# A change to a kernel

A Trainium2 kernel in Tile for eight cores. Each change is traced through the code before it is run; then its result is given, and at the end why.

## The inputs

From the reference program:

~~~python
D_MODEL = 1024
BATCH = 1
SEQ = 128
DEPTH = 1
DEC_BATCH = 1
DEC_SEQ = 512
PAST_LEN = 128
GRID_W = 64
FFT_GROUPS = 4
FFT_GC = 128
FFT_W = FFT_GROUPS * FFT_GC
SGU_GROUPS = 4
SGU_GC = 128
SGU_W = SGU_GROUPS * SGU_GC
SGU_CHUNK = 128
GLA_H = 4
GLA_DK = 128
GLA_DV = 256
GLA_LR = 16
GLA_GATE_NORM = 16.0
GLA_CHUNK = 64
D_FF = 2816
N_BRANCH = 3
N_ADA = 6
LN_EPS = 1e-5
SPLITS = [FFT_W, SGU_W, SGU_W, GLA_H * GLA_DK, GLA_H * GLA_DK, GLA_H * GLA_DV, GLA_H * GLA_DV, 2 * GLA_LR, N_BRANCH * D_MODEL]
D_IN = sum(SPLITS)
kernel_name = "hybrid_fourier_sgu_gla_diffusion_step"
_first_inputs = setup_float32
_narrow_inputs = setup_float32
~~~

The reference program's inputs, by name, type and shape, before any split over the cores:

~~~text
x_prompt: bfloat16 [1, 128, 1024]
x_sample: bfloat16 [1, 512, 1024]
state_gla: bfloat16 [1, 1, 2, 4, 128, 256]
c: bfloat16 [1, 1024]
c_ctx: bfloat16 [1024]
w_in: bfloat16 [1, 1024, 7712]
b_merge: bfloat16 [1, 3, 1024]
w_fft_out: bfloat16 [1, 512, 1024]
sgu_g: bfloat16 [1, 512]
sgu_ws: bfloat16 [1, 4, 128, 128]
sgu_b: bfloat16 [1, 4, 128]
w_sgu_out: bfloat16 [1, 512, 1024]
gla_w2: bfloat16 [1, 2, 16, 512]
gla_b: bfloat16 [1, 2, 512]
gla_norm_g: bfloat16 [1, 256]
w_gla_out: bfloat16 [1, 1024, 1024]
w_o: bfloat16 [1, 1024, 1024]
ln1_g: bfloat16 [1, 1024]
ln1_b: bfloat16 [1, 1024]
w_ada: bfloat16 [1, 1024, 6144]
b_ada: bfloat16 [1, 6144]
w_up: bfloat16 [1, 1024, 5632]
w_dw: bfloat16 [1, 3, 3, 2816]
b_dw: bfloat16 [1, 2816]
w_down: bfloat16 [1, 2816, 1024]
ln2_g: bfloat16 [1, 1024]
ln2_b: bfloat16 [1, 1024]
~~~

## The kernel

This version passes the check below. Parts that the changes do not touch are left out, as marked.

~~~python
import numpy as np
import concourse.bass as bass
from concourse import mybir
ALL = ("core_a", "core_b", "hbm")
PAIR = ("core_a", "core_b")
G8 = [list(range(8))]
BF = mybir.dt.bfloat16
F32 = mybir.dt.float32
A = mybir.AluOpType
ACT = mybir.ActivationFunctionType
EPS = 1e-5
ALPHA = 2.0 ** 0.25
I32 = mybir.dt.int32
def input_shard_spec():
    return {
        "sgu_ws": (None, PAIR, None, None),
        "sgu_b": (None, PAIR, None),
        "sgu_g": (None, ALL),
        "gla_w2": (None, None, None, PAIR),
        "gla_b": (None, None, PAIR),
        "gla_norm_g": (None, "hbm"),
        "state_gla": (None, None, None, PAIR, None, "hbm"),
# ... lines 23 to 66 left out
def kernel(tc, ins, outs):
# ... lines 68 to 70 left out
    class Ordered:
        def __init__(self, eng):
            self.eng = eng
        def __getattr__(self, name):
            f = getattr(self.eng, name)
            def call(*a, **k):
                return tc.keep_in_program_order(f(*a, **k))
            return call
    v_, s_, g_, t_ = [Ordered(e) for e in (nc.vector, nc.scalar, nc.gpsimd, nc.tensor)]
# ... lines 80 to 85 left out
    oh_d = nc.inline_tensor(oh_np.astype(b16), name="c_oh")
    xp = ins["x_prompt"]
    xs = ins["x_sample"]
    w_in = ins["w_in"]
    w_ada = ins["w_ada"]
    with tc.sbuf_pool(name="sb", bufs=1) as sb, tc.psum_pool(name="ps", bufs=1) as ps:
        share = dict(
            xt="R10a", rsv="R10a", xn="R10b", ocr="R10b", yr="R10b", hT="R10c", part="R10c",
            dft="R8a", dg="R8a", afr="R5c", h2r0="R5c", ubr="R5d", h2r1="R5d",
            eP0="E0", gel0="E0", eP1="E1", gel1="E1", eN0="E2", gel2="E2", eN1="E3", act0="E3", qT="E4", act1="E4", kT="E5", act2="E5", sm0="sm0", tr="E8", ors="E8", rc="E9", mT="E9", fT="E6", afs="E6", o2="E7", ubs="E7",
            w_g0="R2h", w_os0="R2h", w_g1="R2i", w_os1="R2i", w_r="R2j", gb10="R2j", w_f="R2k", gb11="R2k",
            ada1="R4a", ap_="R4a",
            W0="R5a", x1="R5a", W1="R5b", tt="R5b",
            w_q="R2a", xn2="R2a", w_k="R2b", yo="R2b", m1="R2c", rg="R2d", m2="R2d",
            sp="R2e", m3="R2e", junk="R2f", xlo="R2f", S0="R2g", xhi="R2g",
        )
        def T(shape, dt, name):
            return sb.tile(shape, dt, name=name, tag=share.get(name, name))
        def big(name):
            return ps.tile([128, 1024], F32, tag="big", bufs=2, name=name)
        def sm(name, dt=F32):
            return ps.tile([128, 512] if dt == F32 else [128, 1024], dt, tag="sm", bufs=4, name=name)
        pid = nc.sync.partition_id()
        pair = pid // 2
        half = pid % 2
        def act(out, in_, func, **k):
            return s_.activation(out, in_, func, **k)
        flight = []
        def nosync(r, prev):
            tc.add_manual_dep(r.ins, prev.ins.name, mybir.DependencyInfo(mybir.DependencyClass.NoSync, mybir.DependencyReason.DATA), reason="order")
            return r
        def ld(dst, src, after=None):
            r = nc.sync.dma_start(out=dst, in_=src)
            n = dst.dtype_size() if hasattr(dst, "dtype_size") else 2
            row = dst.shape[-1] * n
            tot = n
            for e in dst.shape:
                tot *= e
            est = tot / (330.0 if row >= 512 else 180.0) / 1000.0
            dep, ahead = None, 0.0
            for prev, e in reversed(flight):
                if ahead >= 3.6:
                    dep = prev
                    break
                ahead += e
            for d in (dep, after):
                if d is not None:
                    tc.add_manual_dep(
                        r.ins, d.ins.name,
                        mybir.DependencyInfo(mybir.DependencyClass.Sync, mybir.DependencyReason.DATA), reason="load order")
            flight.append((r, est))
            return r
        def wcols(dst, w, col, n, k0=0, k1=8):
            ld(dst, w[0, 128 * k0:128 * k1, bass.ds(col, n)].rearrange("(k p) c -> p k c", p=128))
        crow = T([16, 128], BF, "crow")
        nc.scalar.dma_start(out=crow[0:8, :], in_=ins["c"][0, :].rearrange("(k p) -> k p", p=128))
        nc.scalar.dma_start(out=crow[8:16, :], in_=ins["c_ctx"][:].rearrange("(k p) -> k p", p=128))
        cst = T([128, 8, 128], BF, "cst")
        nc.scalar.dma_start(out=cst[:], in_=cc_d[:, :, :])
        ident = cst[:, 0, :]
        ada1 = T([128, 8, 256], BF, "ada1")
        nc.sync.dma_start(out=ada1[:], in_=w_ada[0, :, bass.ds(pid * 256, 256)].rearrange("(k p) c -> p k c", p=128))
        brow = T([6, 128], BF, "brow")
        xt = T([128, 5, 1024], BF, "xt")
        for i in range(5):
            src = xs[0, 128 * i:128 * i + 128, :] if i < 4 else xp[0, :, :]
            (nc.scalar if i % 2 else nc.sync).dma_start(out=xt[:, i, :], in_=src)
        nc.sync.dma_start(out=brow[0:2, :], in_=ins["b_ada"][0, bass.ds(pid * 256, 256)].rearrange("(q p) -> q p", p=128))
        nc.sync.dma_start(out=brow[2:6, :], in_=ins["b_ada"][0, bass.ds(pid * 512 + 2048, 512)].rearrange("(q p) -> q p", p=128))
        vrow = T([4, 128], BF, "vrow")
        nc.gpsimd.dma_start(out=vrow[0:3, :], in_=ins["b_merge"][0, :, :])
        nc.gpsimd.dma_start(out=vrow[3:4, :], in_=ins["gla_norm_g"][:, :])
        w_ulr = T([128, 8, 96], BF, "w_ulr")
        ld(w_ulr[:, :, 64:96], w_in[0, :, 4608:4640].rearrange("(k p) c -> p k c", p=128))
        wcols(w_ulr[:, :, 0:64], w_in, pid * 64 + 512, 64)
        w2t = T([128, 256], BF, "w2t")
        g_.memset(w2t[64:128, :], 0.0)
        nc.gpsimd.dma_start(out=w2t[64:80, 0:128], in_=ins["gla_w2"][0, 0, :, :])
        nc.gpsimd.dma_start(out=w2t[80:96, 128:256], in_=ins["gla_w2"][0, 1, :, :])
        nc.gpsimd.dma_start(out=w2t[96:97, :], in_=ins["gla_b"][0, :, :].rearrange("(o d) k -> o (d k)", o=1))
        w_k = T([128, 8, 128], BF, "w_k")
        wcols(w_k[:], w_in, pair * 128 + 2048, 128)
        w_vv = T([128, 8, 192], BF, "w_vv")
        wcols(w_vv[:, :, 64:192], w_in, pid * 128 + 2560, 128)
# ... lines 170 to 176 left out
        w_f = T([128, 8, 128], BF, "w_f")
# ... lines 178 to 180 left out
        wsg = T([128, 128], BF, "wsg")
# ... lines 182 to 190 left out
        wdr = T([10, 352], BF, "wdr")
# ... lines 192 to 208 left out
        for nm, t, j in (("w_sgu_out", w_so, 4), ("w_fft_out", w_fo, 4), ("w_gla_out", w_go, 8)):
# ... lines 210 to 215 left out
        CT = (128, 128, 96)
# ... lines 217 to 221 left out
        v_.memset(mhalf[:], -0.5)
        def rsqrt_act(dst, var):
            act(dst, var, ACT.Abs_reciprocal_sqrt, bias=eps_t[0:var.shape[0], :])
        def rsqrt_pool(dst, src, pre=1.0):
            v_.tensor_scalar(dst, src, pre, EPS, A.mult, A.add)
            g_.tensor_tensor(dst, dst, mhalf[:, 0:dst.shape[1]], A.pow)
        def wide(name, use_big=False):
            if use_big:
                return [(big(name), 0, 640)]
            return [(sm(name + "a"), 0, 512), (sm(name + "b"), 512, 640)]
        def part_of(p, a, b):
            for t, c0, c1 in p:
                if c0 <= a and b <= c1:
                    return t[:, a - c0:b - c0]
            raise AssertionError
        def each(p, f):
            for t, c0, c1 in p:
                f(t[:, 0:c1 - c0], slice(c0, c1))
        def send(col, d, s, sem, **kw):
            inc = col.remote_dma_broadcast_einops(d, s, remote_sem=sem, **kw)
            tc.keep_in_program_order(col.last_trigger)
            return inc
        def exchange(pairs, stream=None, **kw):
            with tc.collective(replica_groups=G8, shared_outs=[d for d, _ in pairs], sems=len(pairs), stream=stream) as col:
                for (d, s), sem in zip(pairs, col.sems):
                    inc = send(col, d, s, sem, **kw)
                    col.wait_inc(sem, inc, acquire=[d])
        ce = T([16, 128], F32, "ce")
        act(ce[:], crow[:], ACT.Tanh, scale=0.5)
# ... lines 251 to 262 left out
        def mods_mm(adat, nq, name):
            pm = sm("pm_" + name)
            pmv = pm[:, 0:2 * nq].rearrange("p (q c) -> p q c", c=2)
            for q in range(nq):
                for k in range(8):
                    t_.matmul(pmv[:, q, :], lhsT=adat[:, k, 128 * q:128 * q + 128], rhs=cview[:, k, :], start=(k == 0), stop=(k == 7))
            return pmv
        def mods_add(pmv, nq, boff, name):
            mo = T([128, nq, 2], F32, "mo_" + name)
            v_.tensor_tensor(mo[:], pmv, bT[:, boff:boff + nq].unsqueeze(2).to_broadcast([128, nq, 2]), A.add)
            return mo
# ... lines 274 to 278 left out
        sm0 = T([128, 2], F32, "sm0")
        junk = T([128, 1024], BF, "junk")
        def stat0(i):
            for h in range(2):
                v_.bn_stats(st0[:, i, h, :], xt[:, i, 512 * h:512 * h + 512])
            v_.bn_aggr(mv0[:, i, :], st0[:, i].rearrange("p a b -> p (a b)"))
# ... lines 285 to 287 left out
        vecT = T([128, 4], F32, "vecT")
# ... lines 289 to 297 left out
        def neg(i):
            v_.scalar_tensor_tensor(nb0[:, i:i + 1], mv0[:, i, 0:1], -1.0, rs0[:, i:i + 1], A.mult, A.mult)
        def norm_act(i):
            act(xn[:, i, :], xt[:, i, :], ACT.Identity, scale=rs0[:, i:i + 1], bias=nb0[:, i:i + 1])
        def norm_dve(i):
            v_.tensor_scalar(xn[:, i, :], xt[:, i, :], mv0[:, i, 0:1], rs0[:, i:i + 1], A.subtract, A.mult)
# ... lines 304 to 322 left out
        v_.tensor_scalar_add(sc1[:], rm1[:, 8:16, :], 1.0)
        def pmm(p, w, n, k0, k1):
            for k in range(k0, k1):
                for a, b in ((0, 512), (512, 640)):
                    t_.matmul(part_of(p, a, b)[0:n, :], lhsT=w[:, k, :], rhs=hT[:, k, a:b], start=(k == 0), stop=(k == 7))
        def proj(name, w, n=128, use_big=False):
            p = wide(name, use_big)
            pmm(p, w, n, 0, 8)
            return p
        def busy(n):
            pw_ = sm("pw_")
            for _ in range(n):
                t_.matmul(pw_[:, 0:512], lhsT=ident, rhs=cst[:, 0:4, :].rearrange("p a b -> p (a b)"), start=True, stop=True)
# ... lines 336 to 351 left out
        v_.tensor_copy(ul[0:96, :], p_u[0:96, 0:640])
        kT = T([128, 640], BF, "kT")
        v_.tensor_copy(kT[:], p_k[:, 0:640])
        vvg = T([128, 5, 192], BF, "vvg")
        vv = vvg[:, :, 64:192]
        def vproj(b):
            p_v = sm("p_v%d" % b)
            n = 2 if b < 2 else 1
            for i in range(2 * b, 2 * b + n):
                for k in range(8):
                    t_.matmul(p_v[:, 192 * (i % 2):192 * (i % 2) + 192], lhsT=hT[:, k, 128 * i:128 * i + 128], rhs=w_vv[:, k, :], start=(k == 0), stop=(k == 7))
            v_.tensor_copy(vvg[:, 2 * b:2 * b + n, :], p_v[:, 0:192 * n].rearrange("p (t f) -> p t f", f=192))
        vproj(0)
        sp = T([128, 5, 256], BF, "sp")
        pz = big("pz")
        pz4 = sm("pz4")
        for i in range(5):
            o = pz[:, 256 * i:256 * i + 256] if i < 4 else pz4[:, 0:256]
            t_.matmul(o, lhsT=ul[64:97, 128 * i:128 * i + 128], rhs=w2t[64:97, :], start=True, stop=True)
        act(sp[:, 0:4, :], pz[:].rearrange("p (i f) -> p i f", i=4), ACT.Softplus, scale=-1.0)
        act(sp[:, 4, :], pz4[:, 0:256], ACT.Softplus, scale=-1.0)
        vproj(1)
        pG, eN, eP, dec, kg = [], [], [], [], []
        for d in range(2):
            pG.append(big("pG%d" % d))
            for i in range(5):
                t_.matmul(pG[d][:, 128 * i:128 * i + 128], lhsT=sp[:, i, 128 * d:128 * d + 128], rhs=cst[:, 1 + d, :], start=True, stop=True)
            eN.append(T([128, 640], BF, "eN%d" % d))
            eP.append(T([128, 640], BF, "eP%d" % d))
# ... lines 381 to 400 left out
        qT = T([128, 640], BF, "qT")
        each(p_q, lambda p, sl: act(qT[:, sl], p, ACT.Copy, scale=128.0 ** -0.5))
        S = [T([128, 10, 128], BF, "S%d" % d) for d in range(2)]
        W = [T([128, 10, 128], F32, "W%d" % d) for d in range(2)]
# ... lines 405 to 419 left out
        def state(d, c, pc):
            if d == 0:
                act(S[d][:, c, :], W[d][:, pc, :], ACT.Copy, scale=dec[d][:, pc:pc + 1])
            else:
                g_.tensor_scalar(S[d][:, c, :], W[d][:, pc, :], dec[d][:, pc:pc + 1], 0.0, A.mult, A.add)
        def scan(n):
            for d in range(2):
                c = n if d == 0 else 7 - n
                o = 512 * (c % 2) + 128 * (c // 2)
                u = pU[d][:, o:o + 128]
                if n == 0:
                    v_.tensor_tensor(W[d][:, c, :], u, s0[:, d, :], A.add)
                else:
                    pc = c - 1 if d == 0 else c + 1
                    state(d, c, pc)
                    v_.scalar_tensor_tensor(W[d][:, c, :], W[d][:, pc, :], dec[d][:, pc:pc + 1], u, A.mult, A.add)
        p_r = proj("p_r", w_r)
        for n in range(3):
            scan(n)
        tr = T([128, 640], BF, "tr")
        rc = T([128, 640], BF, "rc")
        rg = T([128, 640], F32, "rg")
        each(p_r, lambda p, sl: act(tr[:, sl], p, ACT.Tanh, scale=0.5))
        each(p_r, lambda p, sl: act(rc[:, sl], p, ACT.Copy))
        p_f = proj("p_f", w_f)
        qg, am = [], []
        for d in range(2):
            qg.append(T([128, 640], BF, "qg%d" % d))
            v_.tensor_mul(qg[d][:], qT[:], eP[d][:])
        def intra(d):
            pA = wide("pA%d" % d)
            for i in range(5):
                sl = slice(128 * i, 128 * i + 128)
                t_.matmul(part_of(pA, 128 * i, 128 * i + 128), lhsT=kg[d][:, sl], rhs=qg[d][:, sl], start=True, stop=True)
            return pA
        def mask(d, pA):
            a_ = T([128, 640], BF, "am%d" % d)
            each(pA, lambda p, sl: v_.tensor_tensor(
                a_[:, sl].rearrange("p (i c) -> p i c", c=128), p.rearrange("p (i c) -> p i c", c=128),
                cst[:, 3 + d, :].unsqueeze(1).to_broadcast([128, (sl.stop - sl.start) // 128, 128]), A.mult))
            am.append(a_)
        pA0 = intra(0)
        for n in range(3, 5):
            scan(n)
        fT = T([128, 640], BF, "fT")
        each(p_f, lambda p, sl: act(fT[:, sl], p, ACT.Copy))
        pA1 = intra(1)
        for n in range(5, 8):
            scan(n)
        mask(0, pA0)
        mask(1, pA1)
        for d in range(2):
            state(d, 9 if d == 0 else 8, 8 if d == 0 else 9)
        v_.scalar_tensor_tensor(rg[:], tr[:], 1.0, rc[:], A.add, A.mult)
        p_o = big("p_o")
        for i in range(5):
            sl = slice(128 * i, 128 * i + 128)
            mm = [(vv[:, i, :], am[0][:, sl], sl), (vv[:, i, :], am[1][:, sl], sl)]
            for c in (2 * i, 2 * i + 1):
                cl = slice(64 * c, 64 * c + 64)
                for d in range(2):
                    first = (c == (0 if d == 0 else 7)) if c < 8 else (c == (8 if d == 0 else 9))
                    if first and c >= 8:
                        continue
                    lt = s0[:, d, :] if first else S[d][:, c, :]
                    mm.append((lt, qg[d][:, cl], cl))
            for n, (lt, rh, osl) in enumerate(mm):
                t_.matmul(p_o[:, osl], lhsT=lt, rhs=rh, start=(n == 0), stop=(n == len(mm) - 1), skip_group_check=True)
        ocs = T([128, 640], BF, "ocs")
        CUT = ((0, 384), (384, 640))
        for c0, c1 in CUT:
            v_.scalar_tensor_tensor(ocs[:, c0:c1], p_o[:, c0:c1], vecT[:, 3:4], rg[:, c0:c1], A.mult, A.mult)
        o2 = T([128, 640], BF, "o2")
        act(o2[:], p_o[:, 0:640], ACT.Square)
        ocr = T([128, 8, 640], BF, "ocr")
        exchange([(ocr[:, :, c0:c1], ocs[:, c0:c1]) for c0, c1 in CUT], "o", repeat="R (p m) f -> S (R p) m f", sizes=dict(m=8))
        vg = T([128, 5, 64], F32, "vg")
        uT = T([64, 640], BF, "uT")
        act(vg[:], vvg[:, :, 0:64], ACT.Gelu_apprx_tanh)
        act(uT[:], ul[0:64, :], ACT.Gelu_apprx_tanh)
        p_p = big("p_p")
        for i in range(5):
            t_.matmul(p_p[:, 128 * i:128 * i + 128], lhsT=fT[:, 128 * i:128 * i + 128], rhs=cst2[:], start=True, stop=True)
        fp = T([128, 5, 128], BF, "fp")
        act(fp[:], p_p[:, 0:640].rearrange("p (i c) -> p i c", i=5), ACT.Copy)
        vst = T([128, 5, 6], F32, "vst")
        for i in range(5):
            v_.bn_stats(vst[:, i, :], vg[:, i, :])
        vsr = T([128, 8, 5, 6], F32, "vsr")
        exchange([(vsr[:], vst[:])], "v", repeat="R p a b -> S p R a b")
        for d in range(2):
            b = 9 if d == 0 else 8
            g_.tensor_scalar(fin[:, d, :], W[d][:, b, :], dec[d][:, b:b + 1], 0.0, A.mult, A.add)
        tg = []
        def gate(n):
            p_g = proj("p_g%d" % n, w_g[n])
            t = T([128, 640], BF, "tg%d" % n)
            each(p_g, lambda p, sl: act(t[:, sl], p, ACT.Tanh, scale=0.5, bias=vecT[:, n:n + 1]))
            tg.append(t)
        gate(0)
        p_s = sm("p_s")
        for i in range(5):
            t_.matmul(p_s[:, i:i + 1], lhsT=o2[:, 128 * i:128 * i + 128], rhs=one_t[:], start=True, stop=True)
        sss = T([128, 5], F32, "sss")
        v_.tensor_copy(sss[:], p_s[:, 0:5])
        ssr = T([128, 8, 5], F32, "ssr")
        exchange([(ssr[:], sss[:])], "s", repeat="R p f -> S p R f")
        wsT = T([128, 128], BF, "wsT")
        pw = sm("pw", BF)
        t_.transpose(pw[:, 0:128], wsg[:], ident)
        v_.tensor_copy(wsT[:], pw[:, 0:128])
        wdT = T([128, 3, 10], F32, "wdT")
        pwd = sm("pwd", BF)
        for ct in range(3):
            t_.transpose(pwd[0:CT[ct], 16 * ct:16 * ct + 10], wdr[:, 128 * ct:128 * ct + CT[ct]], ident[0:10, 0:10])
        for ct in range(3):
            v_.tensor_copy(wdT[0:CT[ct], ct, :], pwd[0:CT[ct], 16 * ct:16 * ct + 10])
        p_a = big("p_a")
        for i in range(4):
            for e in range(2):
                t_.matmul(p_a[0:64, 0:512], lhsT=fp[:, i, 64 * e:64 * e + 64], rhs=dft[:, e, i, :], start=(i == 0 and e == 0), stop=(i == 3 and e == 1))
        for e in range(2):
            t_.matmul(p_a[0:64, 512:640], lhsT=fp[:, 4, 64 * e:64 * e + 64], rhs=dfp[:, e, :], start=(e == 0), stop=(e == 1))
        afs = T([64, 640], BF, "afs")
        act(afs[:], p_a[0:64, 0:640], ACT.Copy)
        afr = T([128, 4, 640], BF, "afr")
        exchange([(afr[:], afs[:])], "a", repeat="R (p m) f -> S (R p) m f", sizes=dict(m=4))
        vmv = T([128, 5, 2], F32, "vmv")
        vs2 = T([128, 5, 8, 6], F32, "vs2")
# ... lines 549 to 568 left out
        ubs = T([64, 640], BF, "ubs")
# ... lines 570 to 572 left out
        fir = T([128, 2, 8, 128], BF, "fir")
# ... lines 574 to 578 left out
        act(rst[:].rearrange("p h i -> p (h i)"), s4[:].rearrange("p h i -> p (h i)"), ACT.Abs_reciprocal_sqrt, scale=1.0 / 256, bias=eps_t[:])
        def rowgate_t(n, off, mul):
            gc = T([128, 2, 8], BF, "gc%d" % n)
            v_.tensor_copy(gc[:], rm2[:, off:off + 8, :].rearrange("p k c -> p c k"))
            pg = sm("pgT", BF)
            t_.transpose(pg[0:16, 0:128], gc[:].rearrange("p c k -> p (c k)"), ident)
            gr = T([16, 128], BF, "gr%d" % n)
            v_.tensor_scalar_mul(gr[:], pg[0:16, 0:128], mul)
            return gr
        def rowgate(n, c, gr):
            pb = big("pb%d%d" % (n, c))
            for k in range(8):
                t_.matmul(pb[:, 128 * k:128 * k + 128], lhsT=oh[:, 8 * c + k, :], rhs=gr[:], start=True, stop=True)
            gbt = T([128, 1024], BF, "gb%d%d" % (n, c))
            act(gbt[:], pb[:, :], ACT.Copy)
            return gbt
        def yout(name, w, src, nk, cuts, use_big=False):
            p = wide(name, use_big)
            for a, b in cuts:
                for j in range(nk):
                    t_.matmul(part_of(p, a, b), lhsT=w[:, j, :], rhs=src[:, j, a:b], start=(j == 0), stop=(j == nk - 1))
            return p
        gr1 = rowgate_t(0, 0, 0.5)
        m1 = T([128, 640], F32, "m1")
        m2 = T([128, 640], F32, "m2")
        m3 = T([128, 640], F32, "m3")
        mT = T([128, 640], BF, "mT")
        ya = yout("ya", w_fo, afr, 4, ((0, 512), (512, 640)))
        each(ya, lambda p, sl: v_.scalar_tensor_tensor(m1[:, sl], tg[0][:, sl], 1.0, p, A.add, A.mult))
        gb1 = [rowgate(0, c, gr1) for c in range(2)]
        rsb = T([128, 5, 128], BF, "rsb")
        v_.tensor_copy(
            rsb[:].rearrange("p i (h q) -> p h i q", h=4),
            rst[:].unsqueeze(3).to_broadcast([128, 4, 5, 32]))
        p_b = big("p_b")
        for i in range(5):
            t_.matmul(p_b[:, 128 * i:128 * i + 128], lhsT=rsb[:, i, :], rhs=ident, start=True, stop=True)
        ors = T([128, 640], BF, "ors")
        act(ors[:], p_b[:, 0:640], ACT.Copy)
        yb = yout("yb", w_so, ubr, 4, ((0, 512), (512, 640)))
        c0, c1 = CUT[0]
        mul0 = v_.tensor_tensor(ocr[:, :, c0:c1], ocr[:, :, c0:c1], ors[:, c0:c1].unsqueeze(1).to_broadcast([128, 8, c1 - c0]), A.mult)
        each(yb, lambda p, sl: v_.scalar_tensor_tensor(m2[:, sl], tg[1][:, sl], 1.0, p, A.add, A.mult))
        g_.tensor_tensor(m1[:], m1[:], m2[:], A.add)
        c0, c1 = CUT[1]
        v_.tensor_tensor(ocr[:, :, c0:c1], ocr[:, :, c0:c1], ors[:, c0:c1].unsqueeze(1).to_broadcast([128, 8, c1 - c0]), A.mult)
        yc = wide("yc", True)[0][0]
        for a, b in ((0, 384), (384, 512), (512, 640)):
            for j in range(8):
                t_.matmul(yc[:, a:b], lhsT=w_go[:, j, :], rhs=ocr[:, j, a:b], start=(j == 0), stop=(j == 7))
        w_os = [T([128, 1024], BF, "w_os%d" % c) for c in range(2)]
        for c in range(2):
            v_.tensor_mul(w_os[c][:], w_o[:], gb1[c][:])
        for n, (c0, c1) in enumerate(CUT):
            v_.scalar_tensor_tensor(m3[:, c0:c1], tg[2][:, c0:c1], 1.0, yc[:, c0:c1], A.add, A.mult)
            v_.tensor_tensor(mT[:, c0:c1], m3[:, c0:c1], m1[:, c0:c1], A.add)
        lnv = {}
        for nm in ("ln1_g", "ln1_b", "ln2_g", "ln2_b"):
            lnv[nm] = T([80, 1024], BF, nm)
            ld(lnv[nm][:], ins[nm][0:1, :].to_broadcast([80, 1024]), after=mul0)
        w_ua = T([128, 8, 352], BF, "w_ua")
        w_ug = T([128, 8, 352], BF, "w_ug")
        for w, off in ((w_ua, 0), (w_ug, 2816)):
            for h in range(2):
                wcols(w[:, 4 * h:4 * h + 4, :], ins["w_up"], pid * 352 + off, 352, 4 * h, 4 * h + 4)
        w_dn = T([128, 3, 1024], BF, "w_dn")
        for ct in range(3):
            ld(w_dn[0:CT[ct], ct, :], ins["w_down"][0, 128 * ct:128 * ct + CT[ct], :])
        for d in range(2):
            nc.sync.dma_start(
                out=outs[2][0, 0, d, :, :, :].rearrange("h k v -> k h v"),
                in_=fir[:, d, :, :].rearrange("p (h s) v -> p h (s v)", s=2))
        def rscatter(nm, stream, p, partial, middle):
            part = T([128, 5, 1024], BF, "part")
            rsv = T([128, 5, 1024], BF, "rsv")
            with tc.collective(replica_groups=G8, shared_outs=[rsv[:]], sems=5, stream=stream) as col:
                for i in range(5):
                    if i % 3 < 2 or nm == "p_y":
                        pd = big("pd_%s%d" % (nm, i))
                        pd = [pd[:, 0:512], pd[:, 512:1024]]
                    else:
                        pd = [sm("pd_%s%d%d" % (nm, i, h))[:] for h in range(2)]
                    partial(pd, i)
                    v_.tensor_copy(part[:, i, 0:512], pd[0])
                    act(part[:, i, 512:1024], pd[1], ACT.Copy)
                    inc = send(col, rsv[:, i, :], part[:, i, :], col.sems[i], rearrange="R (S j) n -> S (R j) n", sizes=dict(j=16))
                    col.wait_inc(col.sems[i], inc, acquire=[rsv[:, i, :]])
            middle()
            for i in range(5):
                for h in range(2):
                    t_.matmul(p[h][0:80, :], lhsT=rsel[:, i, :], rhs=rsv[:, i, 512 * h:512 * h + 512], start=False, stop=(i == 4))
            return [t[0:80, :] for t in p]
        def base1(p):
            for h in range(2):
                sl = slice(512 * h, 512 * h + 512)
                t_.matmul(p[h][0:80, :], lhsT=cst[0:80, 6, 0:80], rhs=xo[:, sl], start=True, stop=False)
                t_.matmul(p[h][0:80, :], lhsT=cst[0:80, 7, 0:80], rhs=xo[:, sl], start=False, stop=False)
        def partial1(p, i):
            for h in range(2):
                t_.matmul(p[h], lhsT=mT[:, 128 * i:128 * i + 128], rhs=w_os[i // 4][:, 512 * h:512 * h + 512], start=True, stop=True)
        p_x = [sm("p_x0"), sm("p_x1")]
        base1(p_x)
        gb2 = []
        sc2 = T([128, 8, 2], F32, "sc2")
        def middle1():
            v_.tensor_scalar_add(sc2[:], rm2[:, 16:24, :], 1.0)
            gr2 = rowgate_t(1, 24, 1.0)
            gb2.extend(rowgate(1, c, gr2) for c in range(2))
        p_x = rscatter("p_x", "r", p_x, partial1, middle1)
        dg = T([128, 27, 128], BF, "dg")
        for ct in range(3):
            n = CT[ct]
            for tp in range(9):
                g_.tensor_scalar(dg[0:n, 9 * ct + tp, 0:n], ident[0:n, 0:n], wdT[0:n, ct, tp:tp + 1], 0.0, A.mult, A.add)
        def lnorm(t, name):
            st = T([80, 2, 6], F32, "st_" + name)
            mv = T([80, 2], F32, "mv_" + name)
            rs = T([80, 1], F32, "rs_" + name)
            for h in range(2):
                v_.bn_stats(st[:, h, :], t[h])
            v_.bn_aggr(mv[:], st[:].rearrange("p a b -> p (a b)"))
            rsqrt_act(rs[:], mv[:, 1:2])
            return mv, rs
        def affine(p, gname, bname, name, out):
            mv, rs = lnorm(p, name)
            tt = T([80, 1024], F32, "tt")
            for h in range(2):
                sl = slice(512 * h, 512 * h + 512)
                v_.scalar_tensor_tensor(tt[:, sl], p[h], mv[:, 0:1], lnv[gname][:, sl], A.subtract, A.mult)
                v_.scalar_tensor_tensor(out[:, sl], tt[:, sl], rs[:], lnv[bname][:, sl], A.mult, A.add)
# ... lines 709 to 718 left out
        with tc.collective(replica_groups=G8, shared_outs=[h2r[0][:], h2r[1][:]], sems=2) as col:
            for h in range(2):
# ... lines 721 to 724 left out
                for c, sl in ((0, slice(0, 64)), (1, slice(64, 80))):
# ... lines 726 to 731 left out
                    v_.tensor_tensor(th[:], pv[:, :, sl], sc2[:, 4 * h:4 * h + 4, c].unsqueeze(2).to_broadcast([128, 4, n]), A.mult)
                    v_.tensor_tensor(h2[h][:, :, sl], th[:], rm2[:, 8 + 4 * h:12 + 4 * h, c].unsqueeze(2).to_broadcast([128, 4, n]), A.add)
                inc = send(col, h2r[h][:], h2[h][:], col.sems[h], repeat="R p k f -> S p R k f")
                col.wait_inc(col.sems[h], inc, acquire=[h2r[h][:]])
        def up(name, w, ct):
            p = big(name)
            n = CT[ct]
            for k in range(8):
                lt = w[:, k, 128 * ct:128 * ct + n]
                r = h2r[k // 4][:, :, k % 4, :].rearrange("p r (i j) -> p i r j", i=5)
                t_.matmul(p[0:n, 0:512], lhsT=lt, rhs=r[:, 0:4], start=(k == 0), stop=(k == 7))
                t_.matmul(p[0:n, 512:640], lhsT=lt, rhs=r[:, 4], start=(k == 0), stop=(k == 7))
            return p
        ap_ = T([128, 3, 10, 66], BF, "ap_")
        pp_ = T([128, 3, 130], BF, "pp_")
        g_.memset(ap_[:], 0.0)
        g_.memset(pp_[:], 0.0)
        xhi = T([80, 1024], BF, "xhi")
        xlo = T([80, 1024], BF, "xlo")
        act(xhi[:], x1[:], ACT.Copy, scale=ALPHA)
        v_.scalar_tensor_tensor(xlo[:], x1[:], ALPHA, xhi[:], A.mult, A.subtract)
        busy(8)
        def base2(p):
            for h in range(2):
                sl = slice(512 * h, 512 * h + 512)
                t_.matmul(p[h][0:80, :], lhsT=ident[0:80, 0:80], rhs=xhi[:, sl], start=True, stop=False)
                t_.matmul(p[h][0:80, :], lhsT=ident[0:80, 0:80], rhs=xlo[:, sl], start=False, stop=False)
        p_y = [sm("p_y0"), sm("p_y1")]
        base2(p_y)
        w_ds = [w_dn, T([128, 3, 1024], BF, "w_ds1")]
        actv = []
        for ct in range(3):
            n = CT[ct]
            p_a2 = up("p_ua%d" % ct, w_ua, ct)
            v_.tensor_copy(ap_[0:n, ct, 1:9, 1:65], p_a2[0:n, 0:512].rearrange("p (r c) -> p r c", r=8))
            act(pp_[0:n, ct, 1:129], p_a2[0:n, 512:640], ACT.Copy)
            p_g2 = up("p_ug%d" % ct, w_ug, ct)
            p_c = wide("p_c%d" % ct)
            for tp in range(9):
                dy, dx = tp // 3, tp % 3
                t_.matmul(part_of(p_c, 0, 512)[0:n, :], lhsT=dg[0:n, 9 * ct + tp, 0:n], rhs=ap_[0:n, ct, dy:dy + 8, dx:dx + 64], start=(tp == 0), stop=(tp == 8))
            for dx in range(3):
                t_.matmul(part_of(p_c, 512, 640)[0:n, :], lhsT=dg[0:n, 9 * ct + 3 + dx, 0:n], rhs=pp_[0:n, ct, dx:dx + 128], start=(dx == 0), stop=(dx == 2))
            if ct < 2:
                c = 1 - ct
                for q in range(3):
                    v_.tensor_mul(w_ds[c][0:CT[q], q, :], w_dn[0:CT[q], q, :], gb2[c][0:CT[q], :])
            gel = T([128, 640], BF, "gel%d" % ct)
            actv.append(T([128, 640], BF, "act%d" % ct))
            each(p_c, lambda p, sl: act(gel[0:n, sl], p[0:n, :], ACT.Gelu_apprx_tanh, bias=wdT[0:n, ct, 9:10]))
            v_.tensor_tensor(actv[ct][0:n, :], gel[0:n, :], p_g2[0:n, 0:640], A.mult)
        def partial2(p, i):
            for ct in range(3):
                n = CT[ct]
                for h in range(2):
                    sl = slice(512 * h, 512 * h + 512)
                    t_.matmul(p[h], lhsT=actv[ct][0:n, 128 * i:128 * i + 128], rhs=w_ds[i // 4][0:n, ct, sl], start=(ct == 0), stop=(ct == 2))
        act(warm[:], eps_t[:], ACT.Abs_reciprocal_sqrt)
        p_y = rscatter("p_y", "r", p_y, partial2, lambda: None)
        yo = T([80, 1024], BF, "yo")
        affine(p_y, "ln2_g", "ln2_b", "c", yo)
        yr = T([128, 5, 1024], BF, "yr")
        with tc.collective(replica_groups=G8, shared_outs=[yr[:]], sems=5) as col:
            for i in range(5):
                inc = send(col, yr[:, i, :], yo[16 * i:16 * i + 16, :], col.sems[i], repeat="R p f -> S (R p) f")
                col.wait_inc(col.sems[i], inc, acquire=[yr[:, i, :]])
        for i in range(5):
            dst = outs[1][0, 128 * i:128 * i + 128, :] if i < 4 else outs[0][0, :, :]
            (nc.scalar if i % 2 else nc.sync).dma_start(out=dst, in_=yr[:, i, :])
~~~

## The check

Each version is built for the chip and then run in the instruction-level simulator with its race detector on. The run must end, and the outputs must be finite and agree with the reference within bounds. A version can fail by a data race, a semaphore race, a deadlock, NaN or inf, wrong values, a read of memory that it has not written, or a refusal by the build. The simulator fills memory that was never written with NaN and refuses most reads of bytes that still belong to an earlier tile. Tile gives a tile its slot at its first write; tiles of one tag take their slots in the order in which the code first writes them, while other ready work may be reordered; a deadlock over slots is found when the kernel is built.

## Change 1, to the kernel above

~~~diff
--- before.py
+++ after.py
@@ -1,6 +1,7 @@
 import numpy as np
 import concourse.bass as bass
 from concourse import mybir
+from concourse.libnrt import PhysicalAddress, get_dma_mask_from_physical, logical_to_physical_core_id
 ALL = ("core_a", "core_b", "hbm")
 PAIR = ("core_a", "core_b")
 G8 = [list(range(8))]
@@ -92,7 +93,7 @@
         share = dict(
             xt="R10a", rsv="R10a", xn="R10b", ocr="R10b", yr="R10b", hT="R10c", part="R10c",
             dft="R8a", dg="R8a", afr="R5c", h2r0="R5c", ubr="R5d", h2r1="R5d",
-            eP0="E0", gel0="E0", eP1="E1", gel1="E1", eN0="E2", gel2="E2", eN1="E3", act0="E3", qT="E4", act1="E4", kT="E5", act2="E5", sm0="sm0", tr="E8", ors="E8", rc="E9", mT="E9", fT="E6", afs="E6", o2="E7", ubs="E7",
+            eP0="E0", gel0="E0", eP1="E1", gel1="E1", eN0="E2", gel2="E2", eN1="E3", act0="E3", qT="E4", act1="E4", kT="E5", act2="E5", sm0="sm0", tr="E8", nrm="nrm", ors="E8", rc="E9", mT="E9", fT="E6", afs="E6", o2="E7", ubs="E7",
             w_g0="R2h", w_os0="R2h", w_g1="R2i", w_os1="R2i", w_r="R2j", gb10="R2j", w_f="R2k", gb11="R2k",
             ada1="R4a", ap_="R4a",
             W0="R5a", x1="R5a", W1="R5b", tt="R5b",
@@ -106,6 +107,7 @@
         def sm(name, dt=F32):
             return ps.tile([128, 512] if dt == F32 else [128, 1024], dt, tag="sm", bufs=4, name=name)
         pid = nc.sync.partition_id()
+        pid_a = nc.scalar.partition_id()
         pair = pid // 2
         half = pid % 2
         def act(out, in_, func, **k):
@@ -114,7 +116,7 @@
         def nosync(r, prev):
             tc.add_manual_dep(r.ins, prev.ins.name, mybir.DependencyInfo(mybir.DependencyClass.NoSync, mybir.DependencyReason.DATA), reason="order")
             return r
-        def ld(dst, src, after=None):
+        def ld(dst, src, after=None, limit=3.0):
             r = nc.sync.dma_start(out=dst, in_=src)
             n = dst.dtype_size() if hasattr(dst, "dtype_size") else 2
             row = dst.shape[-1] * n
@@ -124,7 +126,7 @@
             est = tot / (330.0 if row >= 512 else 180.0) / 1000.0
             dep, ahead = None, 0.0
             for prev, e in reversed(flight):
-                if ahead >= 3.6:
+                if ahead >= limit:
                     dep = prev
                     break
                 ahead += e
@@ -135,23 +137,27 @@
                         mybir.DependencyInfo(mybir.DependencyClass.Sync, mybir.DependencyReason.DATA), reason="load order")
             flight.append((r, est))
             return r
-        def wcols(dst, w, col, n, k0=0, k1=8):
-            ld(dst, w[0, 128 * k0:128 * k1, bass.ds(col, n)].rearrange("(k p) c -> p k c", p=128))
+        def wcols(dst, w, col, n, k0=0, k1=8, **k):
+            ld(dst, w[0, 128 * k0:128 * k1, bass.ds(col, n)].rearrange("(k p) c -> p k c", p=128), **k)
         crow = T([16, 128], BF, "crow")
+        brow = T([6, 128], BF, "brow")
+        xt = T([128, 5, 1024], BF, "xt")
+        cst = T([128, 8, 128], BF, "cst")
+        ident = cst[:, 0, :]
+        ada1 = T([128, 8, 256], BF, "ada1")
+        def xload(eng, i):
+            eng.dma_start(out=xt[:, i, :], in_=xs[0, 128 * i:128 * i + 128, :] if i < 4 else xp[0, :, :])
         nc.scalar.dma_start(out=crow[0:8, :], in_=ins["c"][0, :].rearrange("(k p) -> k p", p=128))
         nc.scalar.dma_start(out=crow[8:16, :], in_=ins["c_ctx"][:].rearrange("(k p) -> k p", p=128))
-        cst = T([128, 8, 128], BF, "cst")
         nc.scalar.dma_start(out=cst[:], in_=cc_d[:, :, :])
-        ident = cst[:, 0, :]
-        ada1 = T([128, 8, 256], BF, "ada1")
+        xload(nc.sync, 0)
         nc.sync.dma_start(out=ada1[:], in_=w_ada[0, :, bass.ds(pid * 256, 256)].rearrange("(k p) c -> p k c", p=128))
-        brow = T([6, 128], BF, "brow")
-        xt = T([128, 5, 1024], BF, "xt")
-        for i in range(5):
-            src = xs[0, 128 * i:128 * i + 128, :] if i < 4 else xp[0, :, :]
-            (nc.scalar if i % 2 else nc.sync).dma_start(out=xt[:, i, :], in_=src)
-        nc.sync.dma_start(out=brow[0:2, :], in_=ins["b_ada"][0, bass.ds(pid * 256, 256)].rearrange("(q p) -> q p", p=128))
-        nc.sync.dma_start(out=brow[2:6, :], in_=ins["b_ada"][0, bass.ds(pid * 512 + 2048, 512)].rearrange("(q p) -> q p", p=128))
+        nc.scalar.dma_start(out=brow[0:2, :], in_=ins["b_ada"][0, bass.ds(pid_a * 256, 256)].rearrange("(q p) -> q p", p=128))
+        nc.scalar.dma_start(out=brow[2:6, :], in_=ins["b_ada"][0, bass.ds(pid_a * 512 + 2048, 512)].rearrange("(q p) -> q p", p=128))
+        xload(nc.scalar, 1)
+        xload(nc.sync, 2)
+        xload(nc.scalar, 3)
+        xload(nc.sync, 4)
         vrow = T([4, 128], BF, "vrow")
         nc.gpsimd.dma_start(out=vrow[0:3, :], in_=ins["b_merge"][0, :, :])
         nc.gpsimd.dma_start(out=vrow[3:4, :], in_=ins["gla_norm_g"][:, :])
@@ -362,6 +368,15 @@
                     t_.matmul(p_v[:, 192 * (i % 2):192 * (i % 2) + 192], lhsT=hT[:, k, 128 * i:128 * i + 128], rhs=w_vv[:, k, :], start=(k == 0), stop=(k == 7))
             v_.tensor_copy(vvg[:, 2 * b:2 * b + n, :], p_v[:, 0:192 * n].rearrange("p (t f) -> p t f", f=192))
         vproj(0)
+        wsT = T([128, 128], BF, "wsT")
+        wdT = T([128, 3, 10], F32, "wdT")
+        pw = sm("pw", BF)
+        t_.transpose(pw[:, 0:128], wsg[:], ident)
+        for ct in range(3):
+            t_.transpose(pw[0:CT[ct], 128 + 16 * ct:128 + 16 * ct + 10], wdr[:, 128 * ct:128 * ct + CT[ct]], ident[0:10, 0:10])
+        act(wsT[:], pw[:, 0:128], ACT.Copy)
+        for ct in range(3):
+            act(wdT[0:CT[ct], ct, :], pw[0:CT[ct], 128 + 16 * ct:128 + 16 * ct + 10], ACT.Copy)
         sp = T([128, 5, 256], BF, "sp")
         pz = big("pz")
         pz4 = sm("pz4")
@@ -441,7 +456,6 @@
         rg = T([128, 640], F32, "rg")
         each(p_r, lambda p, sl: act(tr[:, sl], p, ACT.Tanh, scale=0.5))
         each(p_r, lambda p, sl: act(rc[:, sl], p, ACT.Copy))
-        p_f = proj("p_f", w_f)
         qg, am = [], []
         for d in range(2):
             qg.append(T([128, 640], BF, "qg%d" % d))
@@ -461,13 +475,14 @@
         pA0 = intra(0)
         for n in range(3, 5):
             scan(n)
+        mask(0, pA0)
+        pA1 = intra(1)
+        p_f = proj("p_f", w_f)
+        for n in range(5, 8):
+            scan(n)
+        mask(1, pA1)
         fT = T([128, 640], BF, "fT")
         each(p_f, lambda p, sl: act(fT[:, sl], p, ACT.Copy))
-        pA1 = intra(1)
-        for n in range(5, 8):
-            scan(n)
-        mask(0, pA0)
-        mask(1, pA1)
         for d in range(2):
             state(d, 9 if d == 0 else 8, 8 if d == 0 else 9)
         v_.scalar_tensor_tensor(rg[:], tr[:], 1.0, rc[:], A.add, A.mult)
@@ -488,11 +503,23 @@
         ocs = T([128, 640], BF, "ocs")
         CUT = ((0, 384), (384, 640))
         for c0, c1 in CUT:
-            v_.scalar_tensor_tensor(ocs[:, c0:c1], p_o[:, c0:c1], vecT[:, 3:4], rg[:, c0:c1], A.mult, A.mult)
+            o_sent = v_.scalar_tensor_tensor(ocs[:, c0:c1], p_o[:, c0:c1], vecT[:, 3:4], rg[:, c0:c1], A.mult, A.mult)
         o2 = T([128, 640], BF, "o2")
         act(o2[:], p_o[:, 0:640], ACT.Square)
         ocr = T([128, 8, 640], BF, "ocr")
         exchange([(ocr[:, :, c0:c1], ocs[:, c0:c1]) for c0, c1 in CUT], "o", repeat="R (p m) f -> S (R p) m f", sizes=dict(m=8))
+        lnv = {}
+        for nm in ("ln1_g", "ln1_b", "ln2_g", "ln2_b"):
+            lnv[nm] = T([80, 1024], BF, nm)
+            ld(lnv[nm][:], ins[nm][0:1, :].to_broadcast([80, 1024]), after=o_sent, limit=1.5)
+        w_ua = T([128, 8, 352], BF, "w_ua")
+        w_ug = T([128, 8, 352], BF, "w_ug")
+        for w, off in ((w_ua, 0), (w_ug, 2816)):
+            for h in range(2):
+                wcols(w[:, 4 * h:4 * h + 4, :], ins["w_up"], pid * 352 + off, 352, 4 * h, 4 * h + 4, limit=1.5)
+        w_dn = T([128, 3, 1024], BF, "w_dn")
+        for ct in range(3):
+            ld(w_dn[0:CT[ct], ct, :], ins["w_down"][0, 128 * ct:128 * ct + CT[ct], :], limit=1.5)
         vg = T([128, 5, 64], F32, "vg")
         uT = T([64, 640], BF, "uT")
         act(vg[:], vvg[:, :, 0:64], ACT.Gelu_apprx_tanh)
@@ -524,16 +551,6 @@
         v_.tensor_copy(sss[:], p_s[:, 0:5])
         ssr = T([128, 8, 5], F32, "ssr")
         exchange([(ssr[:], sss[:])], "s", repeat="R p f -> S p R f")
-        wsT = T([128, 128], BF, "wsT")
-        pw = sm("pw", BF)
-        t_.transpose(pw[:, 0:128], wsg[:], ident)
-        v_.tensor_copy(wsT[:], pw[:, 0:128])
-        wdT = T([128, 3, 10], F32, "wdT")
-        pwd = sm("pwd", BF)
-        for ct in range(3):
-            t_.transpose(pwd[0:CT[ct], 16 * ct:16 * ct + 10], wdr[:, 128 * ct:128 * ct + CT[ct]], ident[0:10, 0:10])
-        for ct in range(3):
-            v_.tensor_copy(wdT[0:CT[ct], ct, :], pwd[0:CT[ct], 16 * ct:16 * ct + 10])
         p_a = big("p_a")
         for i in range(4):
             for e in range(2):
@@ -598,13 +615,14 @@
                 for j in range(nk):
                     t_.matmul(part_of(p, a, b), lhsT=w[:, j, :], rhs=src[:, j, a:b], start=(j == 0), stop=(j == nk - 1))
             return p
-        gr1 = rowgate_t(0, 0, 0.5)
         m1 = T([128, 640], F32, "m1")
         m2 = T([128, 640], F32, "m2")
         m3 = T([128, 640], F32, "m3")
         mT = T([128, 640], BF, "mT")
         ya = yout("ya", w_fo, afr, 4, ((0, 512), (512, 640)))
         each(ya, lambda p, sl: v_.scalar_tensor_tensor(m1[:, sl], tg[0][:, sl], 1.0, p, A.add, A.mult))
+        gr1 = rowgate_t(0, 0, 0.5)
+        gr2 = rowgate_t(1, 24, 1.0)
         gb1 = [rowgate(0, c, gr1) for c in range(2)]
         rsb = T([128, 5, 128], BF, "rsb")
         v_.tensor_copy(
@@ -616,12 +634,15 @@
         ors = T([128, 640], BF, "ors")
         act(ors[:], p_b[:, 0:640], ACT.Copy)
         yb = yout("yb", w_so, ubr, 4, ((0, 512), (512, 640)))
-        c0, c1 = CUT[0]
-        mul0 = v_.tensor_tensor(ocr[:, :, c0:c1], ocr[:, :, c0:c1], ors[:, c0:c1].unsqueeze(1).to_broadcast([128, 8, c1 - c0]), A.mult)
+        def rescale(n):
+            c0, c1 = CUT[n]
+            for eng, m0, m1_ in ((g_, 6, 8), (v_, 0, 6)):
+                o = ocr[:, m0:m1_, c0:c1]
+                eng.tensor_tensor(o, o, ors[:, c0:c1].unsqueeze(1).to_broadcast([128, m1_ - m0, c1 - c0]), A.mult)
+        rescale(0)
         each(yb, lambda p, sl: v_.scalar_tensor_tensor(m2[:, sl], tg[1][:, sl], 1.0, p, A.add, A.mult))
-        g_.tensor_tensor(m1[:], m1[:], m2[:], A.add)
-        c0, c1 = CUT[1]
-        v_.tensor_tensor(ocr[:, :, c0:c1], ocr[:, :, c0:c1], ors[:, c0:c1].unsqueeze(1).to_broadcast([128, 8, c1 - c0]), A.mult)
+        rescale(1)
+        v_.tensor_tensor(m1[:], m1[:], m2[:], A.add)
         yc = wide("yc", True)[0][0]
         for a, b in ((0, 384), (384, 512), (512, 640)):
             for j in range(8):
@@ -632,22 +653,6 @@
         for n, (c0, c1) in enumerate(CUT):
             v_.scalar_tensor_tensor(m3[:, c0:c1], tg[2][:, c0:c1], 1.0, yc[:, c0:c1], A.add, A.mult)
             v_.tensor_tensor(mT[:, c0:c1], m3[:, c0:c1], m1[:, c0:c1], A.add)
-        lnv = {}
-        for nm in ("ln1_g", "ln1_b", "ln2_g", "ln2_b"):
-            lnv[nm] = T([80, 1024], BF, nm)
-            ld(lnv[nm][:], ins[nm][0:1, :].to_broadcast([80, 1024]), after=mul0)
-        w_ua = T([128, 8, 352], BF, "w_ua")
-        w_ug = T([128, 8, 352], BF, "w_ug")
-        for w, off in ((w_ua, 0), (w_ug, 2816)):
-            for h in range(2):
-                wcols(w[:, 4 * h:4 * h + 4, :], ins["w_up"], pid * 352 + off, 352, 4 * h, 4 * h + 4)
-        w_dn = T([128, 3, 1024], BF, "w_dn")
-        for ct in range(3):
-            ld(w_dn[0:CT[ct], ct, :], ins["w_down"][0, 128 * ct:128 * ct + CT[ct], :])
-        for d in range(2):
-            nc.sync.dma_start(
-                out=outs[2][0, 0, d, :, :, :].rearrange("h k v -> k h v"),
-                in_=fir[:, d, :, :].rearrange("p (h s) v -> p h (s v)", s=2))
         def rscatter(nm, stream, p, partial, middle):
             part = T([128, 5, 1024], BF, "part")
             rsv = T([128, 5, 1024], BF, "rsv")
@@ -678,12 +683,10 @@
                 t_.matmul(p[h], lhsT=mT[:, 128 * i:128 * i + 128], rhs=w_os[i // 4][:, 512 * h:512 * h + 512], start=True, stop=True)
         p_x = [sm("p_x0"), sm("p_x1")]
         base1(p_x)
-        gb2 = []
         sc2 = T([128, 8, 2], F32, "sc2")
         def middle1():
             v_.tensor_scalar_add(sc2[:], rm2[:, 16:24, :], 1.0)
-            gr2 = rowgate_t(1, 24, 1.0)
-            gb2.extend(rowgate(1, c, gr2) for c in range(2))
+            busy(6)
         p_x = rscatter("p_x", "r", p_x, partial1, middle1)
         dg = T([128, 27, 128], BF, "dg")
         for ct in range(3):
@@ -742,6 +745,10 @@
                 t_.matmul(p[0:n, 0:512], lhsT=lt, rhs=r[:, 0:4], start=(k == 0), stop=(k == 7))
                 t_.matmul(p[0:n, 512:640], lhsT=lt, rhs=r[:, 4], start=(k == 0), stop=(k == 7))
             return p
+        for d in range(2):
+            nc.sync.dma_start(
+                out=outs[2][0, 0, d, :, :, :].rearrange("h k v -> k h v"),
+                in_=fir[:, d, :, :].rearrange("p (h s) v -> p h (s v)", s=2))
         ap_ = T([128, 3, 10, 66], BF, "ap_")
         pp_ = T([128, 3, 130], BF, "pp_")
         g_.memset(ap_[:], 0.0)
@@ -750,7 +757,8 @@
         xlo = T([80, 1024], BF, "xlo")
         act(xhi[:], x1[:], ACT.Copy, scale=ALPHA)
         v_.scalar_tensor_tensor(xlo[:], x1[:], ALPHA, xhi[:], A.mult, A.subtract)
-        busy(8)
+        gb2 = [rowgate(1, c, gr2) for c in range(2)]
+        busy(4)
         def base2(p):
             for h in range(2):
                 sl = slice(512 * h, 512 * h + 512)
@@ -789,12 +797,32 @@
         act(warm[:], eps_t[:], ACT.Abs_reciprocal_sqrt)
         p_y = rscatter("p_y", "r", p_y, partial2, lambda: None)
         yo = T([80, 1024], BF, "yo")
-        affine(p_y, "ln2_g", "ln2_b", "c", yo)
+        mv, rs = lnorm(p_y, "c")
+        nb = T([80, 1], F32, "nb_c")
+        nrm = T([80, 512], BF, "nrm")
+        tt = T([80, 1024], F32, "tt")
+        v_.scalar_tensor_tensor(tt[:, 0:512], p_y[0], mv[:, 0:1], lnv["ln2_g"][:, 0:512], A.subtract, A.mult)
+        v_.scalar_tensor_tensor(nb[:], mv[:, 0:1], -1.0, rs[:], A.mult, A.mult)
+        act(nrm[:], p_y[1], ACT.Identity, scale=rs[:], bias=nb[:])
+        v_.scalar_tensor_tensor(yo[:, 0:512], tt[:, 0:512], rs[:], lnv["ln2_b"][:, 0:512], A.mult, A.add)
+        for eng, c0, c1 in ((g_, 384, 512), (v_, 0, 384)):
+            eng.tensor_tensor(nrm[:, c0:c1], nrm[:, c0:c1], lnv["ln2_g"][:, 512 + c0:512 + c1], A.mult)
+            eng.tensor_tensor(yo[:, 512 + c0:512 + c1], nrm[:, c0:c1], lnv["ln2_b"][:, 512 + c0:512 + c1], A.add)
         yr = T([128, 5, 1024], BF, "yr")
         with tc.collective(replica_groups=G8, shared_outs=[yr[:]], sems=5) as col:
-            for i in range(5):
-                inc = send(col, yr[:, i, :], yo[16 * i:16 * i + 16, :], col.sems[i], repeat="R p f -> S (R p) f")
-                col.wait_inc(col.sems[i], inc, acquire=[yr[:, i, :]])
+            for arm in tc.SwitchCoreId([mybir.EngineType.Pool], n=128):
+                r = arm.logical % 8
+                first = logical_to_physical_core_id(arm.logical - r, arm.node_id_4)
+                pa = PhysicalAddress.from_phys(first, node_id=arm.node_id_4)
+                mask_of = [
+                    get_dma_mask_from_physical(logical_to_physical_core_id(arm.logical - r + q, arm.node_id_4), first) for q in range(8)]
+                for i in range(5):
+                    col.remote_dma(
+                        yr[16 * r:16 * r + 16, i, :], yo[16 * i:16 * i + 16, :], remote_sem=col.sems[i],
+                        pid=pa.pnc, routing_id=pa.rid, dma_engine_mask=mask_of[r])
+                if r == 0:
+                    for i in range(5):
+                        col.wait_inc(col.sems[i], sum(bin(m).count("1") for m in mask_of), acquire=[yr[:, i, :]])
         for i in range(5):
             dst = outs[1][0, 128 * i:128 * i + 128, :] if i < 4 else outs[0][0, :, :]
             (nc.scalar if i % 2 else nc.sync).dma_start(out=dst, in_=yr[:, i, :])
~~~

### Trace

1. Hunks in order.
 - Import of three `libnrt` helpers.
 - `share` gains `nrm="nrm"`; `pid_a` is read on the scalar engine.
 - `ld` takes `limit` (3.0 instead of 3.6), and `wcols` forwards it.
 - Start loads are reordered; `brow` moves to the scalar queue; `xt` goes through `xload`.
 - `wsT`/`wdT` move to just after `vproj(0)`, in one `sm` tile `pw`, evacuated by ScalarE.
 - `p_f`, `mask(0)`, `pA1` are reordered (tag `sm`).
 - `lnv`, `w_ua`, `w_ug`, `w_dn` loads move to after the "o" exchange, the `lnv` loads behind `o_sent`.
 - `gr1` moves after `ya`; `gr2` joins it.
 - `rescale` splits the `ocr` product between Pool and Vector; the `m1 += m2` add moves to Vector.
 - `gb2` moves out of `middle1`; the `busy` counts change; the `fir` output DMA moves later.
 - The last `affine` is written out, with `nrm`, `nb_c`, `tt`.
 - The last exchange into `yr` becomes `remote_dma` inside `tc.SwitchCoreId`, with a wait only under `if r == 0`.

2. Start loads. All five `xt[:, i, :]` are issued once: 0, 2, 4 on sync and 1, 3 on scalar. `brow[0:2]` and `brow[2:6]` cover all six rows, at the same columns, with a register owned by the issuing engine. Each tile is created before its DMA. Tile tracks the DMAs to their readers, so the order between the queues carries no burden.

3. Early transposes. Is `pw` large enough for both uses? A bf16 `sm` tile is 1024 columns, 2 KiB, one bank. Columns 0 to 127 hold `wsT`; the small ones start at 128, 144, 160 and take 10 each, ending at 170. Each count is even and each start falls on a 4-byte boundary, which matters because the Trainium skill's PSUM page says narrow transposes write two-element words. The 10-element runs therefore land where addressed.
 For ct = 2 only 96 rows are written, and `pw[0:CT[ct], ...]` reads only 96. The clearing of bits by later transposes does not erase data. The loads of `wsg` and `wdr` are in left-out lines, but both tiles are created before this place. ScalarE may read bf16 PSUM and writes SBUF.

4. The `sm` ring, four slots, around the scan. First writes now run `p_ra`, `p_rb`, `pA0a`, `pA0b`, `pA1a`, `pA1b`, `p_fa`, `p_fb`.
 - `pA1a/b` need the `p_r` slots, freed by the Tanh and Copy into `tr` and `rc`, issued before.
 - `p_fa/b` need the `pA0` slots, freed by `mask(0, pA0)`, now ahead of `intra(1)`.
 - `mask(1, pA1)` waits only for PE work that precedes `p_f`.
 Could Vector wait on PE while PE waits on Vector? `mask(0)` needs only `pA0`; `scan(5)` to `scan(7)` need `pU`, written earlier. No circle arises. `am` still gets index 0 and then index 1.

5. Moved weight loads. The moved tiles `ln*`, `w_ua`, `w_ug`, `w_dn` are absent from `share`, so each has its own tag and overwrites no older tile. `o_sent` is the second `ocs` product, for columns 384 to 640, and depends on no load that follows it on sync. The old `mul0` was named only by the removed loads in the printed lines.
 With `limit=1.5` the walk over `flight` picks an earlier load as dependency, never a later one. Sync can stand still behind `o_sent`, but the inputs to `o_sent` were loaded by earlier entries. The `fir` DMA is now behind them, and its tile has its own tag.

6. Gates. `gr2` reads `rm2[:, 24:32, :]`; the neighbouring `gr1` reads `rm2` at the same place, so the tile exists by then. `rowgate_t(0)` and `(1)` each take one `sm` slot, freed by a Vector multiply. The `ya` slots are freed by the preceding `each(ya, ...)`.
 `gb10` and `gb11` take R2j and R2k after `w_r` and `w_f`, whose projections are long past. `gb2` is built before the `ct` loop that reads `gb2[c]`. In `middle1`, `busy(6)` takes one `sm` slot beside `p_x0` and `p_x1`; the `pd` tiles are evacuated by then.

7. `rescale`. For n = 0 Pool covers m 6 and 7 and Vector covers m 0 to 5, columns 0 to 384; for n = 1 the same with columns 384 to 640. The eight m are covered once. Operands are SBUF and start at partition 0, so Pool is legal and no quadrant mismatch occurs. The `m1` add follows both `m2` writes, and `m3`/`mT` follow it.

8. Last normalisation. `tt[:, 0:512]` is (p − mean)·g, then times `rs` plus b. The second half is p·rs − mean·rs, then times g plus b: the same formula. After the statistics, ScalarE reads `p_y[1]`, Vector reads `p_y[0]`, separate banks. Pool touches only `nrm`, `lnv` and `yo`, all SBUF. Columns 384–512 and 0–384 together cover 512. `nrm` adds 1 KiB per partition; the total cannot be formed.

9. Last exchange, sender side. The old code was `repeat="R p f -> S (R p) f"`: every core R put 16 rows into `yr` on every core S. The new code computes `first = logical_to_physical_core_id(arm.logical - r, ...)` and sends with `pid=pa.pnc, routing_id=pa.rid`.
 For r = 0, i = 0: rows 0:16 of `yo` go to `yr[0:16, 0, :]` on the first core. For r = 3, i = 2: `yo[32:48]` goes to `yr[48:64, 2, :]` on the first core. For r = 7, i = 4: `yo[64:80]` goes to `yr[112:128, 4, :]` on the first core. The first core gets all 128 rows of all five slices. There is no other destination.

10. Last exchange, waits. Semaphore i on the first core gets increments from eight senders; the wait is for the sum of the set bits of the eight masks, consistent with one increment per engine in each mask. Each slice has its own semaphore, so no increments mix. On r = 1 to 7 no increment arrives and no wait is issued, so no hang follows from that.

11. What do cores 1 to 7 do next? The closing loop is outside the switch: `(nc.scalar if i % 2 else nc.sync).dma_start(out=dst, in_=yr[:, i, :])`. It runs on every core. On r = 3 nothing local writes `yr`, and no remote core writes there by step 9. The `acquire=[yr[:, i, :]]` that takes the bytes over is in the r = 0 arm only.
 `yr` shares tag R10b with `xn` and `ocr`, each [128] by 10240 bytes, so those bytes still hold `ocr` on seven cores. The DMA for i = 0 reads them and copies them into `outs[1]`.

12. Can anything save this? If the outputs are taken from the first core alone, the values would be right, since step 9 fills that core's `yr`. The printed lines hold no output description. Yet the read itself takes place on cores 1 to 7, on bytes that still belong to `ocr`, and the check refuses such a read. Whether declaring `yr` in `shared_outs` marks the bytes as taken over, the Trainium skill does not say.

13. Weighing. The earlier hunks close: slots by `mask(0, pA0)`, the gather on the first core by the mask-count wait. What remains is the read of `yr` on seven cores that nobody writes, certain on every schedule. The forecast is a refused read of another tile's bytes; second would be wrong outputs from those cores; a pass is possible if only the first core's bytes are tracked and compared.

Verdict before the run: it reads memory that it has not written, or goes out of bounds (chance of passing: 35 in 100).

### Result

The version read memory that it had not written, or went out of bounds.

~~~text
concourse.bass_interp.WorkerFailure: Worker process crashed during simulation: 2 (exit code 1), 3 (exit code 1), 4 (exit code 1), 5 (exit code 1), 6 (exit code 1), 7 (exit code 1), 8 (exit code 1)
Worker 2 raised RuntimeError: Attempt to read data for sbuf tensor yr_1490 (id: 178) accessed memory that's potentially conflicting with
- ocr_691 (line 104, id: 90)
(The other workers' errors are in this exception's `raised`, and on stderr.)
~~~

## Trying a fix

Step 11 found it: workers 2 to 8 are the seven cores that no sender addresses, and their closing DMAs read `yr_1490` while R10b still holds `ocr_691`. The output reads have to run only where the gather lands, so they go into a core switch.

~~~diff
--- before.py
+++ after.py
@@ -824,5 +824,7 @@
                     for i in range(5):
                         col.wait_inc(col.sems[i], sum(bin(m).count("1") for m in mask_of), acquire=[yr[:, i, :]])
-        for i in range(5):
-            dst = outs[1][0, 128 * i:128 * i + 128, :] if i < 4 else outs[0][0, :, :]
-            (nc.scalar if i % 2 else nc.sync).dma_start(out=dst, in_=yr[:, i, :])
+        for arm in tc.SwitchCoreId([mybir.EngineType.Pool], n=128):
+            if arm.logical % 8 == 0:
+                for i in range(5):
+                    dst = outs[1][0, 128 * i:128 * i + 128, :] if i < 4 else outs[0][0, :, :]
+                    nc.gpsimd.dma_start(out=dst, in_=yr[:, i, :])
~~~

Only the first core now reads `yr`, after the counts that its arm announced, and the DMAs sit on Pool, the engine of the switch. No tile or semaphore slot is added by name. The main risk is that the outputs of the other seven cores, now unwritten, are compared too; the printed lines do not decide that. Empty arms and the mask counts are smaller risks. Chance of passing: 48 in 100.

The patched version passed the check.

The run confirms that the fault lay in the reads on the seven cores; the patched version was not run on a chip. It cures the fault: those cores no longer touch `yr`. It gives up the split of the five output DMAs between `nc.sync` and `nc.scalar`. "the outputs of the other seven cores, now unwritten" is too wide: `outs[2]` is still written on every core. The try guessed at which cores' outputs are compared.

## Why change 1 failed

The rule that most reads of bytes of an earlier tile are refused comes from the check's description. Before the change the broadcast protected the closing loop: it wrote all of `yr` on all eight cores. An `acquire=` writes nothing; it makes later reads and writes of its buffers wait for a count.

On a chip the seven copies would carry old `ocr` values into those cores' `outs[0]` and `outs[1]` (not run). How outputs are collected is not shown; as the patched version passed with neither written there, the check likely takes both from the first core.

The trace in hindsight. The forecast was right. Steps 9 and 11 decided it: one destination, then a read on every core. Step 10 is false at "no wait is issued": the join pads the other arms to the largest announced count, and a dependent after the join waits for it; its no-hang conclusion stands. Step 13's second fault, "wrong outputs from those cores", is no failure under this check: the patched version writes neither `outs[0]` nor `outs[1]` there and passes. The result settles step 12's doubt: `shared_outs` did not take the bytes over. Step 11 is wrong that `acquire=` "takes the bytes over": it writes nothing and holds later accesses of the buffer until the count is reached, so placing it in every arm would not have helped. Step 11's size for `xn` rests on a left-out line; `ocr` and `yr` are 10240 bytes each by the code. Steps 3 and 5 also rested partly on left-out lines.

To carry over. When a broadcast to all cores becomes a push to one, check every read of the destination tile that still runs on all cores, and ask who writes those bytes on each of the others, above all where its tag is shared with an earlier tile.
